# A change to a kernel

A Trainium2 kernel in Tile. Each change is traced through the code before it is run; then its result is given, and at the end why.

## The inputs

From the reference program:

~~~python
D_MODEL = 1024
BATCH = 1
SEQ = 1024
DEPTH = 2
HEAD_DIM = 64
D_MIX = D_MODEL
ATTN_WIDTH = D_MIX // 2
ATTN_Q_HEADS = ATTN_WIDTH // HEAD_DIM
ATTN_KV_HEADS = ATTN_Q_HEADS // 4
ATTN_GROUP = ATTN_Q_HEADS // ATTN_KV_HEADS
KV_WIDTH = ATTN_KV_HEADS * HEAD_DIM
WINDOW = 128
BLOCK = 128
ROPE_THETA = 500000.0
ROT_DIM = HEAD_DIM // 4
GM_WIDTH = D_MIX // 4
GM_HEADS = GM_WIDTH // HEAD_DIM
CHUNK = 128
CONV_CH = D_MIX - ATTN_WIDTH - GM_WIDTH
CONV_WIDTH = 31
CONV_PAD = CONV_WIDTH // 2
D_FF = ((8 * D_MODEL // 3 + 255) // 256) * 256
PLE_DIM = 256
EPS = 1e-6
NEG_INF = -1e30
Q_OFF = 0
K_OFF = Q_OFF + ATTN_WIDTH
V_OFF = K_OFF + KV_WIDTH
GM_OFF = V_OFF + KV_WIDTH
CONV_OFF = GM_OFF + 2 * GM_WIDTH
IN_COLS = CONV_OFF + 2 * CONV_CH
kernel_name = "hymba_style_hybrid_encoder_block"
_first_inputs = setup_inputs
_narrow_inputs = setup_inputs
~~~

The reference program's inputs, by name, type and shape:

~~~text
x: float32 [1, 1024, 1024]
p: float32 [2, 1, 1024, 256]
positions: int32 [1, 1024]
norm_mix_g: float32 [2, 1024]
w_in: float32 [2, 1024, 1792]
q_norm_g: float32 [2, 64]
k_norm_g: float32 [2, 64]
sink: float32 [2, 8]
gm_ln_g: float32 [2, 256]
gm_ln_b: float32 [2, 256]
gm_ws: float32 [2, 4, 128, 128]
gm_bs: float32 [2, 4, 128]
conv_w: float32 [2, 31, 256]
conv_b: float32 [2, 256]
conv_ln_g: float32 [2, 256]
conv_ln_b: float32 [2, 256]
out_norm_g: float32 [2, 1024]
w_out: float32 [2, 1024, 1024]
norm_ffn_g: float32 [2, 1024]
w_gate_up: float32 [2, 1024, 5632]
w_down: float32 [2, 2816, 1024]
ple_norm_g: float32 [2, 1024]
w_ple_gate: float32 [2, 1024, 1024]
w_ple_proj: float32 [2, 256, 1024]
~~~

## The kernel

This version passes the check below. Parts that the changes do not touch are left out, as marked.

~~~python
from contextlib import ExitStack
import concourse.bass as bass
import concourse.tile as tile
from concourse import mybir
from concourse.masks import make_identity
from concourse._compat import with_exitstack
F32 = mybir.dt.float32
F32R = mybir.dt.float32r
I32 = mybir.dt.int32
AF = mybir.ActivationFunctionType
ALU = mybir.AluOpType
AX = mybir.AxisListType
P = 128
S = 1024
D = 1024
NB = S // P
DEPTH = 2
NK = D // P
HD = 64
DFF = 2816
NF = DFF // P
CONV_W = 31
CONV_PAD = 15
PLE = 256
EPS = 1e-6
NEG = -1e30
K_OFF = 512
GU_OFF = 768
GV_OFF = 1024
CA_OFF = 1280
CG_OFF = 1536
INV_FREQ = (1.0, 0.1939227432012558, 0.03760603070259094, 0.007292664609849453,
            0.0014142135623842478, 0.00027424818836152554,
            5.3182957344688475e-05, 1.0313385246263351e-05)
TWO_PI_PARTS = (6.28125, 0.0019350051879882812, 3.019813448190689e-07, 1.0253376273028358e-11)
TWO_PI_ORDER = ((0, 0), (1, 0), (0, 1), (2, 0), (1, 1), (0, 2), (2, 1), (1, 2), (0, 3), (2, 2))
INV_2PI = 0.15915494309189535
MAGIC = 12582912.0
N_U = 38
N_T = 6
FG = 2
PLE_LAG = 2
N_AHEAD = 4
AHEAD = ((0, 1), (2,))
BEHIND = ((3,),)
# ... lines 46 to 56 left out
CONV_RATE = 0.9
CONV_TAIL = 0.9
GM_RATE = 0.8
KV_RATE = 0.6
Q_TICKS = 0
ATT_RATE = 1.3
ATT_LATE = 0.8
ATT_EARLY = 1.2
HALF = (slice(0, 512), slice(512, 1024))
@with_exitstack
def tile_encoder_trunk(ctx: ExitStack, tc: tile.TileContext, x, p, positions, norm_mix_g, w_in,
# ... lines 68 to 71 left out
    cp = ctx.enter_context(tc.tile_pool(name="cp", bufs=1))
    sp = ctx.enter_context(tc.tile_pool(name="sp", bufs=6))
    up = ctx.enter_context(tc.tile_pool(name="up", bufs=N_U))
    tp = ctx.enter_context(tc.tile_pool(name="tp", bufs=N_T))
    wp = ctx.enter_context(tc.tile_pool(name="wp", bufs=3))
    ps_a = ctx.enter_context(tc.tile_pool(name="ps_a", bufs=3, space=bass.MemoryType.PSUM))
    ps_t = ctx.enter_context(tc.tile_pool(name="ps_t", bufs=4, space=bass.MemoryType.PSUM))
    ps_o = ctx.enter_context(tc.tile_pool(name="ps_o", bufs=1, space=bass.MemoryType.PSUM))
    dp = ctx.enter_context(tc.tile_pool(name="dp", bufs=1, space=bass.MemoryType.DRAM))
    uid = [0]
    def nm(s):
        uid[0] += 1
        return f"{s}_{uid[0]}"
    def U(name, dt=F32):
        return up.tile([P, 1024], dt, tag="u", name=nm(name))
    def T(name, dt=F32):
        return tp.tile([P, 512], dt, tag="tmp", name=nm(name))
    def BA():
        return ps_a.tile([P, 512], F32, tag="a", name=nm("pa"))
    def BO():
        return ps_o.tile([P, 512], F32, tag="o", name=nm("po"))
    def BT():
        return ps_t.tile([P, 512], F32, tag="t", name=nm("pt"))
    turn = [0]
    def BU():
        turn[0] = (turn[0] + 1) % 7
        return BT() if turn[0] % 2 else BA()
    def small(n, name="sm"):
        return sp.tile([P, n], F32, tag=f"s{n}", name=nm(name), bufs=28 if n == 4 else 4)
    def f(ap):
        return ap.bitcast(F32)
    def copy_h(dst, src, scale=1.0):
        nc.scalar.activation(dst, src, AF.Copy, scale=scale)
    def sub_l(dst, src, h):
        nc.vector.tensor_tensor(out=dst, in0=src, in1=f(h), op=ALU.subtract)
    def scaled_l(dst, src, col, h):
        nc.vector.scalar_tensor_tensor(out=dst, in0=src, scalar=col, in1=f(h), op0=ALU.mult,
                                       op1=ALU.subtract)
    class Back:
        def __init__(self):
            self.jobs = []
        def add(self, gen, rate):
            self.jobs.append([gen, rate, 0.0])
            return gen
        def rate(self, gen, rate):
            for j in self.jobs:
                if j[0] is gen:
                    j[1] = rate
        def tick(self):
            for j in list(self.jobs):
                j[2] += j[1]
                while j[2] >= 1.0:
                    wait = next(j[0], self)
                    if wait is self:
                        self.jobs.remove(j)
                        break
                    j[2] -= wait or 1.0
        def until(self, gen, cond):
            while not cond() and any(j[0] is gen for j in self.jobs):
                if next(gen, self) is self:
                    self.jobs[:] = [j for j in self.jobs if j[0] is not gen]
        def drain(self, gen=None):
            for j in list(self.jobs):
                if gen is None or j[0] is gen:
                    for _ in j[0]:
                        pass
                    self.jobs.remove(j)
    bg = Back()
    xin = []
    def x_load(c):
        raws = []
        for hb in range(2):
            raw = U("xin").rearrange("p (b m) -> p b m", b=4)
            nc.sync.dma_start(
                out=raw, in_=x[0, hb * 512:(hb + 1) * 512, c * 256:(c + 1) * 256]
                .rearrange("(b q) m -> q b m", q=P))
            raws.append(raw)
        xin.append(raws)
# ... lines 150 to 152 left out
    ident = cp.tile([P, P], F32, name="ident")
    make_identity(nc, ident)
    col_of = {"mix": (0, NK)}
    cols0 = cp.tile([P, 16], F32, name="cols0")
# ... lines 157 to 159 left out
    def col(nme, layer, k):
        b, n = col_of[nme]
        c = b + layer * n + k
        return (cols0 if nme == "mix" else cols1)[:, c:c + 1]
    xd = dp.tile([NK, P, S], F32, name="xd")
    def load_w(src, shape, eng=None, heng=None):
        raw = wp.tile([P, 1024], F32, tag="raw", name=nm("raw"))
        h = wp.tile([P, 1024], F32R, tag="wh", name=nm("wh"))
        l = wp.tile([P, 1024], F32R, tag="wl", name=nm("wl"))
        a, b = shape
        nc.sync.dma_start(out=raw.rearrange("p (a b) -> p a b", a=a), in_=src)
        if heng is None:
            copy_h(h, raw)
        else:
            heng.tensor_copy(out=h, in_=raw)
        (eng or nc.vector).tensor_tensor(out=l, in0=raw, in1=f(h), op=ALU.subtract)
        return (h.rearrange("p (a b) -> p a b", a=a), l.rearrange("p (a b) -> p a b", a=a))
    def rows_of(w, r, n, c, m):
        return w[r:r + n * P, c:c + m].rearrange("(k q) m -> q k m", q=P)
    def step_mm(b, w, hl, first, last):
        wh, wl = w
        nc.tensor.matmul(b, lhsT=wh, rhs=hl[:, 0:512], start=first, stop=False)
        nc.tensor.matmul(b, lhsT=wh, rhs=hl[:, 512:1024], start=False, stop=False)
        nc.tensor.matmul(b, lhsT=wl, rhs=hl[:, 0:512], start=False, stop=last)
    def half_mm(bank, pairs, evac):
        b, n = bank(), len(pairs)
        for i, (w, hl) in enumerate(pairs):
            step_mm(b, w, hl, i == 0, i == n - 1)
            if i % 2 == 1:
                bg.tick()
        evac(b)
    class Norm:
        def __init__(self):
            self.hl = []
            st = U("st")
            self.s, self.bc = st[:, 0:512], st[:, 512:1024]
    def norm_add(n, X, nme, layer):
        m = len(n.hl)
        g = col(nme, layer, m)
        hl = U("hl", F32R)
        copy_h(hl[:, 0:512], X, g)
        scaled_l(hl[:, 512:1024], X, g, hl[:, 0:512])
        n.hl.append(hl)
        add_square(n, X, m)
    def add_square(n, X, m, eng=None):
        if m == 0:
            nc.scalar.activation(n.s, X, AF.Square)
        else:
            sq = T("sq")
            nc.scalar.activation(sq, X, AF.Square)
            (eng or nc.gpsimd).tensor_tensor(out=n.s, in0=n.s, in1=sq, op=ALU.add)
    def rsqrt_cols(dst, src, scale):
        t = small(dst.shape[-1], "ms")
        nc.vector.tensor_scalar(out=t, in0=src, scalar1=scale, scalar2=EPS, op0=ALU.mult,
                                op1=ALU.add)
        nc.gpsimd.tensor_tensor(out=dst, in0=t, in1=mhalf[:, 0:dst.shape[-1]], op=ALU.pow)
    def bcast_rows(r, bank=None):
        ps = (bank or BT)()
        for j in range(4):
            nc.tensor.transpose(ps[:, j * P:(j + 1) * P], r[:, j:j + 1].to_broadcast([P, P]),
                                ident)
        return ps
    def norm_end(n, bank=None):
        norm_stat(n)
        norm_bcast(n, bank)
    def norm_stat(n):
        ps = BO()
        for b in range(4):
            nc.tensor.matmul(ps[:, b:b + 1], lhsT=n.s[:, b * P:(b + 1) * P], rhs=ones, start=True,
                             stop=True)
        n.r = small(4, "rcol")
        rsqrt_cols(n.r, ps[:, 0:4], 1.0 / D)
    def norm_bcast(n, bank=None):
        nc.scalar.copy(n.bc, bcast_rows(n.r, bank))
# ... lines 234 to 237 left out
    ones = cp.tile([P, 1], F32, name="ones")
    nc.vector.memset(ones, 1.0)
    mhalf = cp.tile([P, 32], F32, name="mhalf")
    nc.vector.memset(mhalf, -0.5)
    mask = cp.tile([P, 384], F32, name="mask")
# ... lines 243 to 250 left out
    for nme, src in (("ffn", norm_ffn_g), ("ple", ple_norm_g),
                     ("out", out_norm_g), ("cb", conv_b), ("clg", conv_ln_g),
                     ("clb", conv_ln_b)):
# ... lines 254 to 264 left out
    cols1 = cp.tile([P, n1], F32, name="cols1")
    cols2 = cp.tile([P, 124], F32, name="cols2")
    qkg = cp.tile([P, DEPTH, 2, HD], F32, name="qkg")
    nsink = cp.tile([P, DEPTH, 8], F32, name="nsink")
    psink = cp.tile([P, DEPTH, 8], F32, name="psink")
    cosf = cp.tile([P, NB, 2, 8], F32, name="cosf")
    sinf = cp.tile([P, NB, 2, 8], F32, name="sinf")
# ... lines 272 to 277 left out
    def setup_gen():
# ... lines 279 to 298 left out
        ang, ka, kb, k2, red = (rt[:, i * 64:(i + 1) * 64] for i in range(5))
        v3 = lambda a: a.rearrange("p (b j) -> p b j", j=8)
        def addc(dst, src, c):
            nc.vector.tensor_scalar(out=dst, in0=src, scalar1=c, scalar2=None, op0=ALU.add)
        def reduce(n):
            nc.vector.tensor_copy(out=red, in_=ang)
            for a, b in TWO_PI_ORDER:
                if a < n:
                    nc.vector.scalar_tensor_tensor(out=red, in0=(ka, kb, k2)[a],
                                                   scalar=-TWO_PI_PARTS[b], in1=red, op0=ALU.mult,
                                                   op1=ALU.add)
# ... lines 310 to 317 left out
        yield
        def sin_of(dst, shift):
            reduce(2)
            nc.vector.tensor_scalar(out=k2, in0=red, scalar1=INV_2PI, scalar2=shift, op0=ALU.mult,
# ... lines 322 to 339 left out
    def x_in(m):
        X = U("x0")
        g = col("mix", 0, m)
        for hf, sl in enumerate(HALF):
# ... lines 344 to 349 left out
            scaled_l(hl[:, 512:1024], ps, g, hl[:, 0:512])
            nc.vector.tensor_copy(X[:, sl], ps)
            nrm[hf].hl.append(hl)
            add_square(nrm[hf], X[:, sl], m, nc.vector if m == NK - 1 else None)
        X0.append(X)
    X0 = []
# ... lines 356 to 376 left out
    for layer in range(DEPTH):
        for _ in setup:
# ... lines 379 to 383 left out
        mhl = [[None] * NK for _ in range(2)]
        def merge_out(kt, src, hf):
            g = col("out", layer, kt)
            t = mhl[hf][kt] = U("mhl", F32R)
            copy_h(t[:, 0:512], src, g)
            scaled_l(t[:, 512:1024], src, g, t[:, 0:512])
        glu, acc = [], []
        def taps(c):
# ... lines 392 to 394 left out
            def wcol(t):
                return cols2[:, w0 + 2 * t:w0 + 2 * t + 1]
            nc.vector.tensor_scalar(out=a, in0=glu[c], scalar1=wcol(CONV_PAD),
                                    scalar2=col("cb", layer, c), op0=ALU.mult, op1=ALU.add)
            for t in range(CONV_W):
                d = t - CONV_PAD
                if d == 0:
                    continue
                lo, hi = max(0, -d), S - max(0, d)
                nc.vector.scalar_tensor_tensor(out=a[:, lo:hi], in0=glu[c][:, lo + d:hi + d],
                                               scalar=wcol(t), in1=a[:, lo:hi], op0=ALU.mult,
                                               op1=ALU.add)
                yield
        late_conv = []
        def conv_gen():
# ... lines 410 to 413 left out
            mv = sp.tile([P, 8, 2], F32, tag="cmv", name=nm("cmv"), bufs=1)
            for b2 in range(4):
                ps = BT()
                for b in range(2):
                    tb = b2 * 2 + b
                    for c in range(2):
                        nc.tensor.transpose(ps[:, b * 256 + c * P:b * 256 + (c + 1) * P],
                                            acc[c][:, tb * P:(tb + 1) * P], ident)
                dst = yn[b2 // 2][:, (b2 % 2) * 512:(b2 % 2 + 1) * 512]
                nc.scalar.copy(dst, ps)
                for b in range(2):
                    tb = b2 * 2 + b
                    st = sp.tile([P, 6], F32, tag="cst", name=nm("cst"), bufs=4)
                    nc.vector.bn_stats(out=st, in_=dst[:, b * 256:(b + 1) * 256])
                    nc.vector.bn_aggr(out=mv[:, tb, :], in_=st)
                yield
# ... lines 430 to 432 left out
            for tb in range(NB):
                ysl = yn[tb // 4][:, (tb % 4) * 256:(tb % 4 + 1) * 256]
                nc.vector.tensor_scalar(out=ysl, in0=ysl, scalar1=mv[:, tb, 0:1],
                                        scalar2=r[:, tb:tb + 1], op0=ALU.subtract, op1=ALU.mult)
            yield C2
            oc = acc
            for c in range(2):
                for hb in range(2):
                    ps = BT()
                    for b in range(4):
                        nc.tensor.transpose(ps[:, b * P:(b + 1) * P],
                                            yn[hb][:, b * 256 + c * P:b * 256 + (c + 1) * P], ident)
                    nc.scalar.activation(oc[c][:, hb * 512:(hb + 1) * 512], ps, AF.Silu,
                                         bias=col("clb", layer, c), scale=col("clg", layer, c))
# ... lines 447 to 452 left out
            yield C3
            nc.vector.tensor_tensor(out=sq[0], in0=sq[0], in1=sq[1], op=ALU.add)
            for b in range(NB):
                nc.tensor.matmul(ps[:, b:b + 1], lhsT=sq[0][:, b * P:(b + 1) * P], rhs=ones,
# ... lines 457 to 462 left out
            for hb in range(2):
                bk = bcast_rows(r[:, hb * 4:hb * 4 + 4])
                sl = slice(hb * 512, (hb + 1) * 512)
                for c in range(2):
                    nc.vector.tensor_tensor(out=oc[c][:, sl], in0=oc[c][:, sl], in1=bk,
                                            op=ALU.mult)
                    merge_out(6 + c, oc[c][:, sl], hb)
                    yield
        def in_unit(c0, evac, banks=None):
            if banks:
                for hf, b in enumerate(banks):
                    evac(hf, b)
                return
            wh, wl = load_w(rows_of(w_l, 0, NK, c0, P), (NK, P))
            for hf in range(2):
                half_mm(BA, [((wh[:, k, :], wl[:, k, :]), hl[hf][k]) for k in range(NK)],
                        lambda b: evac(hf, b))
        for c in range(2):
            gs = [T("gs"), T("gs")]
            def ev_gate(hf, b):
                nc.vector.tensor_tensor(out=gs[hf], in0=b, in1=rbc[hf], op=ALU.mult)
                nc.scalar.activation(gs[hf], gs[hf], AF.Sigmoid)
                nc.gpsimd.tensor_tensor(out=gs[hf], in0=gs[hf], in1=rbc[hf], op=ALU.mult)
            in_unit(CG_OFF + c * P, ev_gate, b_first[2 * c] if layer == 0 else None)
            gl = U("glu")
            def ev_val(hf, b):
                nc.vector.tensor_tensor(out=gl[:, HALF[hf]], in0=b, in1=gs[hf], op=ALU.mult)
            in_unit(CA_OFF + c * P, ev_val, b_first[1] if c == 0 and layer == 0 else None)
            glu.append(gl)
            if c == 0:
                conv = bg.add(conv_gen(), CONV_RATE)
        def group(c0, evac):
            eng = nc.gpsimd if layer or c0 != K_OFF else nc.vector
            ws = [load_w(rows_of(w_l, kc * 512, 4, c0, 256), (4, 256), eng)
                  for kc in range(2)]
            for hb in range(2):
                banks = [BA(), BA()]
                for b, kc in ((b0 + b1, kc) for b0 in (0, 2) for kc in range(2) for b1 in range(2)):
                    o = banks[b % 2][:, (b // 2) * 256:(b // 2 + 1) * 256]
                    th, tl = (slice(p0 + b * P, p0 + (b + 1) * P) for p0 in (0, 512))
                    for k in range(4):
                        wh, wl = (t[:, k, :] for t in ws[kc])
                        x_ = hl[hb][kc * 4 + k]
                        nc.tensor.matmul(o, lhsT=x_[:, th], rhs=wh, start=(kc + k == 0),
                                         stop=False)
                        nc.tensor.matmul(o, lhsT=x_[:, th], rhs=wl, start=False, stop=False)
                        nc.tensor.matmul(o, lhsT=x_[:, tl], rhs=wh, start=False,
                                         stop=(kc == 1 and k == 3))
                    bg.tick()
                    if kc == 1:
                        evac(hb, b, o)
        def gather_group(c0, func, name, z=None):
            z = z or [U(name), U(name)]
            def ev(hb, b, bank):
                nc.scalar.activation(z[hb][:, b * 256:(b + 1) * 256], bank, func,
                                     scale=rcol[hb][:, b:b + 1])
            group(c0, ev)
            return z
        wst = U("wst", F32R)
        def gm_weights():
            wsr = U("wsr")
            nc.scalar.dma_start(out=wsr[:, 0:512].rearrange("p (h q) -> p h q", h=4),
                                in_=gm_ws[layer].rearrange("h a b -> a h b"))
            ps = BT()
            for h in range(4):
                nc.tensor.transpose(ps[:, h * P:(h + 1) * P], wsr[:, h * P:(h + 1) * P], ident)
            copy_h(wst[:, 0:512], ps)
            sub_l(wst[:, 512:1024], ps, wst[:, 0:512])
        def gm_gen(zv, late):
            lng = kvt["kd"][:, 0:512].rearrange("p (t c) -> p t c", t=2)
            nc.scalar.dma_start(out=lng[:, 0, :],
                                in_=gm_ln_g[layer:layer + 1, :].to_broadcast([P, 256]))
            nc.scalar.dma_start(out=lng[:, 1, :],
                                in_=gm_ln_b[layer:layer + 1, :].to_broadcast([P, 256]))
            for hb in range(2):
                z3 = zv[hb].rearrange("p (b c) -> p b c", b=4)
                st = sp.tile([P, 4, 6], F32, tag="bst", name=nm("bst"), bufs=2)
                mv = sp.tile([P, 4, 2], F32, tag="bmv", name=nm("bmv"), bufs=2)
# ... lines 541 to 546 left out
                for b in range(4):
                    nc.vector.tensor_scalar(out=z3[:, b, :], in0=z3[:, b, :],
                                            scalar1=mv[:, b, 0:1], scalar2=r[:, b:b + 1],
                                            op0=ALU.subtract, op1=ALU.mult)
                nc.gpsimd.tensor_tensor(out=z3, in0=z3,
                                        in1=lng[:, 0, :].unsqueeze(1).to_broadcast([P, 4, 256]),
                                        op=ALU.mult)
                nc.gpsimd.tensor_tensor(out=z3, in0=z3,
                                        in1=lng[:, 1, :].unsqueeze(1).to_broadcast([P, 4, 256]),
                                        op=ALU.add)
                yield G2
            while not late:
                yield
            zu, = late
            vh, vl = U("gh", F32R), U("gl", F32R)
            gh, gl_ = (t.rearrange("p (b c) -> p b c", b=4) for t in (vh, vl))
            for hb in range(2):
                copy_h(vh, zv[hb])
                sub_l(vl, zv[hb], vh)
                yield G3
                u3 = zu[hb].rearrange("p (b c) -> p b c", b=4)
                for h in range(4):
                    ps = BT()
                    o = ps[:, 0:256]
                    cs = slice(h * HD, (h + 1) * HD)
                    w_h, w_lo = wst[:, h * P:(h + 1) * P], wst[:, 512 + h * P:512 + (h + 1) * P]
                    nc.tensor.matmul(o, lhsT=w_h, rhs=gh[:, :, cs], start=True, stop=False)
                    nc.tensor.matmul(o, lhsT=w_h, rhs=gl_[:, :, cs], start=False, stop=False)
                    nc.tensor.matmul(o, lhsT=w_lo, rhs=gh[:, :, cs], start=False, stop=True)
                    nc.vector.scalar_tensor_tensor(out=u3[:, :, cs],
                                                   in0=o.rearrange("p (b c) -> p b c", b=4),
                                                   scalar=col("gbs", layer, h), in1=u3[:, :, cs],
                                                   op0=ALU.add, op1=ALU.mult)
                    yield
                sq = zv[hb]
# ... lines 582 to 590 left out
                                            scalar1=r[:, b:b + 1], scalar2=None, op0=ALU.mult)
                for ft in range(2):
                    ps = BT()
                    for b in range(4):
                        nc.tensor.transpose(ps[:, b * P:(b + 1) * P],
                                            u3[:, b, ft * P:(ft + 1) * P], ident)
                    merge_out(4 + ft, ps, hb)
                    yield
        rqs = {}
        def head_prep(z4, nh, gi, hb, tmp, kv=None):
            n = 4 * nh
            sq = tmp[:, 0:n * HD]
            nc.scalar.activation(sq.rearrange("p (b h d) -> p b h d", b=4, d=HD), z4, AF.Square)
            ss = small(n, "ss")
            nc.vector.tensor_reduce(out=ss, in_=sq.rearrange("p (a d) -> p a d", d=HD), axis=AX.X,
                                    op=ALU.add)
            r = small(n, "hr")
            rsqrt_cols(r, ss, 1.0 / HD)
            yield H1
            if gi == 0:
                rqs[kv, hb] = r
            else:
                nc.vector.tensor_tensor(
                    out=z4, in0=z4,
                    in1=r.rearrange("p (b h) -> p b h", b=4).unsqueeze(3)
                    .to_broadcast([P, 4, nh, HD]), op=ALU.mult)
            g = qkg[:, layer, gi, :].unsqueeze(1).to_broadcast([P, nh, HD])
            for b in range(4):
                nc.gpsimd.tensor_tensor(out=z4[:, b], in0=z4[:, b], in1=g, op=ALU.mult)
            yield H2
            t1 = tmp[:, 0:n * 16].rearrange("p (b h d) -> p b h d", b=4, d=16)
            t2 = tmp[:, 512:512 + n * 16].rearrange("p (b h d) -> p b h d", b=4, d=16)
            cs = cosf[:, hb * 4:hb * 4 + 4].rearrange("p b t j -> p b (t j)")
            sn = sinf[:, hb * 4:hb * 4 + 4]
            nc.gpsimd.tensor_tensor(out=t1, in0=z4[:, :, :, 0:16],
                                    in1=cs.unsqueeze(2).to_broadcast([P, 4, nh, 16]), op=ALU.mult)
            for t in range(2):
                nc.gpsimd.tensor_tensor(
                    out=t2[:, :, :, t * 8:(t + 1) * 8],
                    in0=z4[:, :, :, (1 - t) * 8:(2 - t) * 8],
                    in1=sn[:, :, t, :].unsqueeze(2).to_broadcast([P, 4, nh, 8]), op=ALU.mult)
            nc.gpsimd.tensor_tensor(out=z4[:, :, :, 0:16], in0=t1, in1=t2, op=ALU.add)
            yield H3
        kvt = {}
        def kv_gen(zkv):
            vh, vl = U("vh", F32R), U("vl", F32R)
            khh = [U("khh", F32R) for _ in range(2)]
            kll = U("kll", F32R)
            tmp, kdt = U("tmp"), U("kd")
            kvt.update(vh=vh, vl=vl, khh=khh, kll=kll, tmp=tmp, kd=kdt)
            for hb in range(2):
                z4 = zkv[hb].rearrange("p (b c) -> p b c", b=4)
                vv = z4[:, :, 128:256]
                vhs = vh[:, hb * 512:(hb + 1) * 512].rearrange("p (b c) -> p b c", b=4)
                vls = vl[:, hb * 512:(hb + 1) * 512].rearrange("p (b c) -> p b c", b=4)
                copy_h(vhs, vv)
                sub_l(vls, vv, vhs)
                kn = z4[:, :, 0:128].rearrange("p b (h d) -> p b h d", d=HD)
                yield from head_prep(kn, 2, 1, hb, tmp)
                kl = tmp
                kd = kdt.bitcast(F32R).rearrange("p (b h t d) -> p b h t d", b=4, h=2, t=2)
                kl = kl[:, 0:512].rearrange("p (b h d) -> p b h d", b=4, h=2)
                for h in range(2):
                    copy_h(kd[:, :, h], kn[:, :, h].unsqueeze(2).to_broadcast([P, 4, 2, HD]))
                sub_l(kl, kn, kd[:, :, :, 0, :])
                yield
                for i, dst in enumerate((khh[0], khh[1], kll)):
                    ps = BT()
                    for b in range(4):
                        src = f(kd[:, b, i]) if i < 2 else kl[:, b]
                        nc.tensor.transpose(ps[:, b * P:(b + 1) * P],
                                            src.rearrange("p t d -> p (t d)"), ident)
                    copy_h(dst[:, hb * 512:(hb + 1) * 512], ps)
                    yield
        def q_gen(kv):
            for hb in range(2):
                yield from head_prep(zqs[kv][hb].rearrange("p (b h d) -> p b h d", b=4, d=HD), 4, 0,
                                     hb, kvt["tmp"], kv)
        zqs = [None, None]
        ro = {}
        merged = set()
        dens = {}
        qts = {}
        def q_split(kv, b2):
            src = zqs[kv][b2 // 2].rearrange("p (b h d) -> p b h d", b=4, d=HD)
            src = src[:, (b2 % 2) * 2:(b2 % 2) * 2 + 2]
            qs = U("qs", F32R)
            q5 = qs.rearrange("p (b h t d) -> p b h t d", b=2, h=4, t=2)
            nc.vector.tensor_copy(out=q5[:, :, :, kv, :], in_=src)
            nc.gpsimd.tensor_tensor(out=q5[:, :, :, 1 - kv, :], in0=src,
                                    in1=f(q5[:, :, :, kv, :]), op=ALU.subtract)
            yield
            qt = U("qt", F32R)
            for b in range(2):
                ps = BT()
                for h in range(4):
                    nc.tensor.transpose(ps[:, h * P:(h + 1) * P],
                                        f(q5[:, b, h]).rearrange("p t d -> p (t d)"), ident)
                nc.vector.tensor_copy(out=qt[:, b * 512:(b + 1) * 512], in_=ps)
                yield
            qts[kv, b2] = qt
        def span(b):
            lo, hi = max(b - 1, 0), min(b + 1, NB - 1)
            return lo, hi - lo + 1
        class Att:
            def __init__(self, kv, b):
                self.kv, self.b = kv, b
                self.lo, self.nk = span(b)
                self.W = self.nk * P
                self.hs = slice(kv * 4, kv * 4 + 4)
            def begin(self):
                self.mx = small(4, "mx")
                self.sc = [U("sc")[:, 0:768].rearrange("p (g k) -> p g k", g=2)
                           for _ in range(2)]
            def s(self, g):
                return self.sc[g // 2][:, g % 2, 0:self.W]
            def score(self, g):
                kv, b, W = self.kv, self.b, self.W
                ks = slice(self.lo * P, self.lo * P + W)
                mo = (self.lo - (b - 1)) * P
                hr = slice(kv * HD, (kv + 1) * HD)
                ps = BT()
                lq = qts[kv, b // 2][:, (b % 2) * 512 + g * P:(b % 2) * 512 + (g + 1) * P]
                nc.tensor.matmul(ps[:, 0:W], lhsT=lq, rhs=kvt["khh"][kv][:, ks],
                                 start=True, stop=False)
                nc.tensor.matmul(ps[:, 0:W], lhsT=lq[hr], rhs=kvt["kll"][hr, ks],
                                 start=False, stop=True)
                nc.vector.tensor_tensor_reduce(out=self.s(g), in0=ps[:, 0:W],
                                               in1=mask[:, mo:mo + W], scale=1.0, scalar=-3.0e38,
                                               op0=ALU.add, op1=ALU.max,
                                               accum_out=self.mx[:, g:g + 1])
            def peak(self):
                hb, b4 = self.b // 4, self.b % 4
                if hb not in dens:
                    dens[hb] = (sp.tile([P, 4, 8], F32, tag="den", name=nm("den"), bufs=2),
                                sp.tile([P, 4, 8], F32, tag="es", name=nm("es"), bufs=2))
                self.nmx = small(4, "nmx")
                self.den, self.es = (t[:, b4, self.hs] for t in dens[hb])
                self.rq = rqs[self.kv, hb][:, b4 * 4:b4 * 4 + 4]
                nc.vector.tensor_tensor(out=self.mx, in0=self.mx, in1=self.rq, op=ALU.mult)
                nc.vector.scalar_tensor_tensor(out=self.nmx, in0=self.mx, scalar=-1.0,
                                               in1=nsink[:, layer, self.hs], op0=ALU.mult,
                                               op1=ALU.min)
                nc.vector.tensor_tensor(out=self.es, in0=self.nmx, in1=psink[:, layer, self.hs],
                                        op=ALU.add)
            def exp(self, g):
                nc.scalar.activation(self.s(g), self.s(g), AF.Exp, bias=self.nmx[:, g:g + 1],
                                     scale=self.rq[:, g:g + 1], accum_out=self.den[:, g:g + 1])
                if g == 3:
                    nc.scalar.activation(self.es, self.es, AF.Exp)
            def turn(self, kb):
                if kb >= self.nk:
                    return
                if kb == 0:
                    self.pT = {}
                ps = BT()
                for g in range(4):
                    nc.tensor.transpose(ps[:, g * P:(g + 1) * P],
                                        self.sc[g // 2][:, g % 2, kb * P:(kb + 1) * P], ident)
                pT = self.pT[kb] = U("pT", F32R)
                copy_h(pT[:, 0:512], ps)
                sub_l(pT[:, 512:1024], ps, pT[:, 0:512])
            def value(self, kb):
                if kb >= self.nk:
                    return
                if kb == 0:
                    self.po = BO()
                vh, vl, po, pT = kvt["vh"], kvt["vl"], self.po, self.pT.pop(kb)
                vs = slice((self.lo + kb) * P + self.kv * HD, (self.lo + kb) * P + (self.kv + 1) * HD)
                nc.tensor.matmul(po[0:HD, :], lhsT=vh[:, vs], rhs=pT[:, 0:512],
                                 start=(kb == 0), stop=False)
                nc.tensor.matmul(po[0:HD, :], lhsT=vh[:, vs], rhs=pT[:, 512:1024],
                                 start=False, stop=False)
                nc.tensor.matmul(po[0:HD, :], lhsT=vl[:, vs], rhs=pT[:, 0:512],
                                 start=False, stop=(kb == self.nk - 1))
            def out(self):
                kv, b = self.kv, self.b
                if (kv, b // 4) not in ro:
                    ro[kv, b // 4] = U("ro")
                r4 = ro[kv, b // 4].rearrange("p (t b q) -> p t b q", t=2, b=4)
                p4 = self.po.rearrange("p (t e q) -> p t e q", t=2, e=2)
                for e in range(2):
                    nc.scalar.copy(r4[e * HD:(e + 1) * HD, :, b % 4, :], p4[0:HD, :, e, :])
        def merge_attn(hb):
            den, es = dens[hb]
            rd = sp.tile([P, 4, 8], F32, tag="rd", name=nm("rd"), bufs=2)
            nc.vector.tensor_tensor(out=den, in0=den, in1=es, op=ALU.add)
            nc.vector.reciprocal(out=rd, in_=den)
            fx = [U("fx") for _ in range(2)]
            for b2 in range(2):
                nc.vector.tensor_copy(out=fx[b2].rearrange("p (b h d) -> p b h d", b=2, d=HD),
                                      in_=rd[:, b2 * 2:b2 * 2 + 2].unsqueeze(3)
                                      .to_broadcast([P, 2, 8, HD]))
            yield
            os = [ro[kt // 2, hb][:, (kt % 2) * 512:(kt % 2 + 1) * 512] for kt in range(4)]
            s, t = T("as"), T("at")
            for kt, o in enumerate(os):
                ps = BT()
                for b in range(4):
                    c0 = (b % 2) * 512 + kt * P
                    nc.tensor.transpose(ps[:, b * P:(b + 1) * P], fx[b // 2][:, c0:c0 + P], ident)
                nc.vector.tensor_tensor(out=o, in0=o, in1=ps, op=ALU.mult)
                nc.scalar.activation(t if kt else s, o, AF.Square)
                if kt:
                    nc.gpsimd.tensor_tensor(out=s, in0=s, in1=t, op=ALU.add)
                yield
            ps = BT()
            for b in range(4):
                nc.tensor.matmul(ps[:, b:b + 1], lhsT=s[:, b * P:(b + 1) * P], rhs=ones,
                                 start=True, stop=True)
            r = small(4, "ar")
            rsqrt_cols(r, ps[:, 0:4], 1.0 / 512)
            yield
            ps = bcast_rows(r)
            for kt, o in enumerate(os):
                nc.vector.tensor_tensor(out=o, in0=o, in1=ps, op=ALU.mult)
                merge_out(kt, o, hb)
                if kt == 3:
                    merged.add(hb)
                yield
        def att_gen():
            items = [Att(kv, b) for hb in range(2) for kv in range(2)
                     for b in range(hb * 4, hb * 4 + 4)]
            n = len(items)
            side, merging = [], []
            def at(i):
                return items[i] if 0 <= i < n else None
            def aside():
                while side:
                    if next(side[0], bg) is bg:
                        side.pop(0)
                    else:
                        break
            yield from q_split(0, 0)
            for t in range(n + 3):
                while zqs[at(t + 1).kv if at(t + 1) else 0] is None:
                    yield
                x, y, z, w = at(t), at(t - 1), at(t - 2), at(t - 3)
                nx = at(t + 1)
                if nx and nx.b % 2 == 0:
                    side.insert(0, q_split(nx.kv, nx.b // 2))
                if x:
                    x.begin()
# ... lines 834 to 875 left out
                if nx and nx.b % 2 == 0:
                    while (nx.kv, nx.b // 2) not in qts:
                        aside()
                for g_ in list(merging):
# ... lines 880 to 884 left out
        zkv = gather_group(K_OFF, AF.Copy, "zkv")
        kvg = bg.add(kv_gen(zkv), KV_RATE)
        late = []
        zv = gather_group(GV_OFF, AF.Gelu, "zv")
        bg.drain(kvg)
        gm = bg.add(gm_gen(zv, late), GM_RATE)
        late.append(gather_group(GU_OFF, AF.Gelu, "zu"))
        zqs[0] = gather_group(0, AF.Copy, "zq")
        for _ in q_gen(0):
            for _ in range(Q_TICKS):
                bg.tick()
        att = bg.add(att_gen(), ATT_EARLY)
        zqs[1] = gather_group(256, AF.Copy, "zq", zkv)
        late_conv.append(1)
        for _ in q_gen(1):
# ... lines 900 to 903 left out
        X = [[None] * NK for _ in range(2)]
        nrm = [Norm(), Norm()]
        def wo_first():
            for mp in range(4):
                wh, wl = load_w(rows_of(w_out[layer], 512, 4, mp * 256, 256), (4, 256), nc.gpsimd,
                                nc.vector)
                for m in (2 * mp, 2 * mp + 1):
                    cs = slice((m % 2) * P, (m % 2 + 1) * P)
                    xr = wp.tile([P, 1024], F32, tag="raw", name=nm("xr"))
                    nc.sync.dma_start(out=xr, in_=xd[m])
                    for hf, sl in enumerate(HALF):
                        def ev(b):
                            nc.vector.tensor_tensor(out=xr[:, sl], in0=b, in1=xr[:, sl],
                                                    op=ALU.add)
                        half_mm(BA, [((wh[:, k, cs], wl[:, k, cs]), mhl[hf][4 + k])
                                     for k in range(4)], ev)
                    nc.sync.dma_start(out=xd[m], in_=xr)
        def wo_second(hf):
# ... lines 922 to 925 left out
            for mp in range(4):
                wh, wl = load_w(rows_of(w_out[layer], 0, 4, mp * 256, 256), (4, 256), nc.gpsimd,
                                nc.vector)
                xp = xps[mp]
                for m in (2 * mp, 2 * mp + 1):
                    cs = slice((m % 2) * P, (m % 2 + 1) * P)
                    xo = X[hf][m] = xp[:, m % 2]
                    def ev(b):
                        nc.vector.tensor_tensor(out=xo, in0=b, in1=xo, op=ALU.add)
                    half_mm(BA, [((wh[:, k, cs], wl[:, k, cs]), mhl[hf][k]) for k in range(4)], ev)
                    norm_add(nrm[hf], xo, "ffn", layer)
            norm_end(nrm[hf])
        nx = [None, None]
        def gate_up(fi, halves, bank, eng):
            acts, s = {}, {}
            def ff_unit(c0, evac):
                wh, wl = load_w(rows_of(w_gate_up[layer], 0, NK, c0, P), (NK, P), eng, eng and nc.vector)
                for hf in halves:
                    half_mm(bank, [((wh[:, k, :], wl[:, k, :]), nrm[hf].hl[k]) for k in range(NK)],
                            lambda b: evac(hf, b))
            def ev_gate(hf, b):
                t = s[hf] = T("sg")
                bc = nrm[hf].bc
                nc.vector.tensor_tensor(out=t, in0=b, in1=bc, op=ALU.mult)
                nc.scalar.activation(t, t, AF.Silu)
                nc.gpsimd.tensor_tensor(out=t, in0=t, in1=bc, op=ALU.mult)
            def ev_up(hf, b):
                t = s[hf]
                a = acts[hf] = U("act", F32R)
                nc.vector.tensor_tensor(out=t, in0=b, in1=t, op=ALU.mult)
                copy_h(a[:, 0:512], t)
                sub_l(a[:, 512:1024], t, a[:, 0:512])
            ff_unit(fi * P, ev_gate)
            ff_unit(DFF + fi * P, ev_up)
            return acts
        def down(fs, acts, halves, bank, eng, last):
# ... lines 962 to 965 left out
            for m in range(NK):
                cs = slice(m * P, (m + 1) * P)
                for hf in halves:
                    xo = X[hf][m]
                    def ev(b):
                        nc.vector.tensor_tensor(out=xo, in0=b, in1=xo, op=ALU.add)
                    half_mm(bank, [((wh[:, 0, cs], wl[:, 0, cs]), a[hf])
                                   for (wh, wl), a in zip(ws, acts)], ev)
# ... lines 974 to 976 left out
        def ffn(fs, halves, bank=BU, eng=None, last=()):
            acts = [gate_up(fi, halves, bank, eng) for fi in fs]
            flush()
            pend.append((fs, acts, halves, bank, eng, last))
        def flush():
            if pend:
                a = pend.pop()
                down(*a)
                for hf in a[-1]:
                    norm_end(nx[hf], BO)
# ... lines 987 to 990 left out
        for fs in AHEAD:
            ffn(fs, (0,), BA, nc.gpsimd)
        bg.drain()
        flush()
# ... lines 995 to 998 left out
        for f0 in rest:
            ffn(range(f0, min(f0 + FG, NF)), (0, 1), last=(0,) if f0 == rest[-1] else ())
        for f0 in range(0, N_AHEAD, FG):
            ffn(range(f0, min(f0 + FG, N_AHEAD)), (1,), last=(1,) if f0 + FG >= N_AHEAD else ())
        pT = [[U("pT2", F32R) for _ in range(2)] for _ in range(2)]
        for hf in range(2):
            raw = wp.tile([P, 1024], F32, tag="raw", name=nm("pin"))
# ... lines 1006 to 1008 left out
            for c in range(2):
                ps = BT()
                for b in range(4):
                    nc.tensor.transpose(ps[:, b * P:(b + 1) * P], r3[:, b, c * P:(c + 1) * P],
                                        ident)
                t = pT[hf][c]
                copy_h(t[:, 0:512], ps)
                sub_l(t[:, 512:1024], ps, t[:, 0:512])
        flush()
        pw = []
        for c in range(2):
            raw = wp.tile([P, 1024], F32, tag="raw", name=nm("praw"))
            nc.sync.dma_start(out=raw, in_=w_ple_proj[layer, c * P:(c + 1) * P, :])
            ph, pl = U("pwh", F32R), U("pwl", F32R)
            copy_h(ph, raw)
            sub_l(pl, raw, ph)
            pw.append((ph, pl))
        last = layer == DEPTH - 1
        nrm = [None, None]
        def ple(hf):
# ... lines 1029 to 1032 left out
            def finish(m, xo, cs):
# ... lines 1034 to 1039 left out
                for b in range(4):
                    nc.tensor.transpose(ps[:, b * P:(b + 1) * P], xo[:, b * P:(b + 1) * P], ident)
                nc.scalar.copy(o, ps)
                nc.sync.dma_start(out=out[0, hf * 512:(hf + 1) * 512, cs]
                                  .rearrange("(b q) m -> q b m", q=P),
                                  in_=o.rearrange("p (b m) -> p b m", b=4))
            for m in range(NK):
                wh, wl = load_w(rows_of(w_ple_gate[layer], 0, NK, m * P, P), (NK, P))
                s = T("sg")
                cs = slice(m * P, (m + 1) * P)
                xo = X[hf][m]
                def ev_gate(b):
                    nc.vector.tensor_tensor(out=s, in0=b, in1=n.bc, op=ALU.mult)
                    nc.scalar.activation(s, s, AF.Sigmoid)
                def ev_proj(b):
                    nc.vector.tensor_tensor(out=s, in0=b, in1=s, op=ALU.mult)
                bank = BA if last else BU
                half_mm(bank, [((wh[:, k, :], wl[:, k, :]), n.hl[k]) for k in range(NK)], ev_gate)
                half_mm(bank, [((pw[c][0][:, cs], pw[c][1][:, cs]), pT[hf][c]) for c in range(2)],
# ... lines 1059 to 1070 left out
_INS = ['x', 'p', 'positions', 'norm_mix_g', 'w_in', 'q_norm_g', 'k_norm_g', 'sink', 'gm_ln_g',
        'gm_ln_b', 'gm_ws', 'gm_bs', 'conv_w', 'conv_b', 'conv_ln_g', 'conv_ln_b', 'out_norm_g',
        'w_out', 'norm_ffn_g', 'w_gate_up', 'w_down', 'ple_norm_g', 'w_ple_gate', 'w_ple_proj']
_OUTS = [((1, S, D), 'float32')]
def kernel(**inputs):
# ... lines 1076 to 1082 left out
    for name in _INS:
        a = _np.ascontiguousarray(inputs[name])
        arrays[f"in_{name}_dram"] = a
        args.append(nc.dram_tensor(f"in_{name}_dram", a.shape, _mybir.dt.from_np(a.dtype),
                                   kind="ExternalInput").ap())
    for i, (shape, dtype) in enumerate(_OUTS):
        dt = _mybir.dt.from_np(_np.dtype(dtype))
        args.append(nc.dram_tensor(f"out_{i}_dram", shape, dt, kind="ExternalOutput").ap())
# ... lines 1091 to 1095 left out
~~~

## The check

Each version is built for the chip and then run in the instruction-level simulator with its race detector on. The run must end, and the outputs must be finite and agree with the reference within bounds. A version can fail by a data race, a semaphore race, a deadlock, NaN or inf, wrong values, a read of memory that it has not written, or a refusal by the build. The simulator fills memory that was never written with NaN and refuses most reads of bytes that still belong to an earlier tile. Tile gives a tile its slot at its first write; tiles of one tag take their slots in the order in which the code first writes them, while other ready work may be reordered; a deadlock over slots is found when the kernel is built.

## Change 1, to the kernel above

~~~diff
--- before.py
+++ after.py
@@ -633,34 +633,31 @@
             yield H3
         kvt = {}
         def kv_gen(zkv):
-            vh, vl = U("vh", F32R), U("vl", F32R)
+            vhl = [U("vhl", F32R) for _ in range(2)]
             khh = [U("khh", F32R) for _ in range(2)]
-            kll = U("kll", F32R)
+            kll = [U("kll", F32R) for _ in range(2)]
             tmp, kdt = U("tmp"), U("kd")
-            kvt.update(vh=vh, vl=vl, khh=khh, kll=kll, tmp=tmp, kd=kdt)
+            kvt.update(vhl=vhl, khh=khh, kll=kll, tmp=tmp, kd=kdt)
             for hb in range(2):
                 z4 = zkv[hb].rearrange("p (b c) -> p b c", b=4)
-                vv = z4[:, :, 128:256]
-                vhs = vh[:, hb * 512:(hb + 1) * 512].rearrange("p (b c) -> p b c", b=4)
-                vls = vl[:, hb * 512:(hb + 1) * 512].rearrange("p (b c) -> p b c", b=4)
-                copy_h(vhs, vv)
-                sub_l(vls, vv, vhs)
+                vv = z4[:, :, 128:256].rearrange("p b (h d) -> p b h d", d=HD)
+                v5 = vhl[hb].rearrange("p (b h t d) -> p b h t d", b=4, h=2, t=2)
+                copy_h(v5[:, :, :, 0, :], vv)
+                sub_l(v5[:, :, :, 1, :], vv, v5[:, :, :, 0, :])
                 kn = z4[:, :, 0:128].rearrange("p b (h d) -> p b h d", d=HD)
                 yield from head_prep(kn, 2, 1, hb, tmp)
-                kl = tmp
-                kd = kdt.bitcast(F32R).rearrange("p (b h t d) -> p b h t d", b=4, h=2, t=2)
-                kl = kl[:, 0:512].rearrange("p (b h d) -> p b h d", b=4, h=2)
+                kd = kdt.rearrange("p (b h t d) -> p b h t d", b=4, h=2, t=2)
+                for t in range(2):
+                    nc.gpsimd.tensor_copy(out=kd[:, :, :, t, :], in_=kn)
+                yield
+                sl = slice(hb * 512, (hb + 1) * 512)
                 for h in range(2):
-                    copy_h(kd[:, :, h], kn[:, :, h].unsqueeze(2).to_broadcast([P, 4, 2, HD]))
-                sub_l(kl, kn, kd[:, :, :, 0, :])
-                yield
-                for i, dst in enumerate((khh[0], khh[1], kll)):
                     ps = BT()
                     for b in range(4):
-                        src = f(kd[:, b, i]) if i < 2 else kl[:, b]
                         nc.tensor.transpose(ps[:, b * P:(b + 1) * P],
-                                            src.rearrange("p t d -> p (t d)"), ident)
-                    copy_h(dst[:, hb * 512:(hb + 1) * 512], ps)
+                                            kd[:, b, h].rearrange("p t d -> p (t d)"), ident)
+                    copy_h(khh[h][:, sl], ps)
+                    sub_l(kll[h][:, sl], ps, khh[h][:, sl])
                     yield
         def q_gen(kv):
             for hb in range(2):
@@ -674,19 +671,16 @@
         def q_split(kv, b2):
             src = zqs[kv][b2 // 2].rearrange("p (b h d) -> p b h d", b=4, d=HD)
             src = src[:, (b2 % 2) * 2:(b2 % 2) * 2 + 2]
-            qs = U("qs", F32R)
-            q5 = qs.rearrange("p (b h t d) -> p b h t d", b=2, h=4, t=2)
-            nc.vector.tensor_copy(out=q5[:, :, :, kv, :], in_=src)
-            nc.gpsimd.tensor_tensor(out=q5[:, :, :, 1 - kv, :], in0=src,
-                                    in1=f(q5[:, :, :, kv, :]), op=ALU.subtract)
-            yield
             qt = U("qt", F32R)
+            lr = slice((1 - kv) * HD, (2 - kv) * HD)
             for b in range(2):
                 ps = BT()
                 for h in range(4):
                     nc.tensor.transpose(ps[:, h * P:(h + 1) * P],
-                                        f(q5[:, b, h]).rearrange("p t d -> p (t d)"), ident)
-                nc.vector.tensor_copy(out=qt[:, b * 512:(b + 1) * 512], in_=ps)
+                                        src[:, b, h].unsqueeze(1).to_broadcast([P, 2, HD]), ident)
+                q_ = qt[:, b * 512:(b + 1) * 512]
+                copy_h(q_, ps)
+                sub_l(q_[lr], ps[lr], q_[lr])
                 yield
             qts[kv, b2] = qt
         def span(b):
@@ -708,12 +702,11 @@
                 kv, b, W = self.kv, self.b, self.W
                 ks = slice(self.lo * P, self.lo * P + W)
                 mo = (self.lo - (b - 1)) * P
-                hr = slice(kv * HD, (kv + 1) * HD)
                 ps = BT()
                 lq = qts[kv, b // 2][:, (b % 2) * 512 + g * P:(b % 2) * 512 + (g + 1) * P]
                 nc.tensor.matmul(ps[:, 0:W], lhsT=lq, rhs=kvt["khh"][kv][:, ks],
                                  start=True, stop=False)
-                nc.tensor.matmul(ps[:, 0:W], lhsT=lq[hr], rhs=kvt["kll"][hr, ks],
+                nc.tensor.matmul(ps[:, 0:W], lhsT=lq, rhs=kvt["kll"][kv][:, ks],
                                  start=False, stop=True)
                 nc.vector.tensor_tensor_reduce(out=self.s(g), in0=ps[:, 0:W],
                                                in1=mask[:, mo:mo + W], scale=1.0, scalar=-3.0e38,
@@ -755,22 +748,24 @@
                     return
                 if kb == 0:
                     self.po = BO()
-                vh, vl, po, pT = kvt["vh"], kvt["vl"], self.po, self.pT.pop(kb)
-                vs = slice((self.lo + kb) * P + self.kv * HD, (self.lo + kb) * P + (self.kv + 1) * HD)
-                nc.tensor.matmul(po[0:HD, :], lhsT=vh[:, vs], rhs=pT[:, 0:512],
-                                 start=(kb == 0), stop=False)
-                nc.tensor.matmul(po[0:HD, :], lhsT=vh[:, vs], rhs=pT[:, 512:1024],
-                                 start=False, stop=False)
-                nc.tensor.matmul(po[0:HD, :], lhsT=vl[:, vs], rhs=pT[:, 0:512],
-                                 start=False, stop=(kb == self.nk - 1))
+                kb_ = self.lo + kb
+                po, pT = self.po, self.pT.pop(kb)
+                v = kvt["vhl"][kb_ // 4][:, (kb_ % 4) * 256 + self.kv * P:][:, 0:P]
+                nc.tensor.matmul(po, lhsT=v, rhs=pT[:, 0:512], start=(kb == 0), stop=False)
+                nc.tensor.matmul(po, lhsT=v, rhs=pT[:, 512:1024], start=False,
+                                 stop=(kb == self.nk - 1))
             def out(self):
                 kv, b = self.kv, self.b
                 if (kv, b // 4) not in ro:
                     ro[kv, b // 4] = U("ro")
-                r4 = ro[kv, b // 4].rearrange("p (t b q) -> p t b q", t=2, b=4)
+                r4 = ro[kv, b // 4].rearrange("p (t b q) -> p t b q", t=2, b=4)[:, :, b % 4, :]
                 p4 = self.po.rearrange("p (t e q) -> p t e q", t=2, e=2)
-                for e in range(2):
-                    nc.scalar.copy(r4[e * HD:(e + 1) * HD, :, b % 4, :], p4[0:HD, :, e, :])
+                lo_, hi_ = slice(0, HD), slice(HD, P)
+                t3 = T("ot")[:, 0:256].rearrange("p (t q) -> p t q", t=2)
+                nc.scalar.copy(t3[lo_], p4[hi_, :, 0, :])
+                nc.scalar.copy(r4[hi_], p4[lo_, :, 1, :])
+                nc.vector.tensor_tensor(out=r4[lo_], in0=p4[lo_, :, 0, :], in1=t3[lo_], op=ALU.add)
+                nc.vector.tensor_tensor(out=r4[hi_], in0=p4[hi_, :, 1, :], in1=r4[hi_], op=ALU.add)
         def merge_attn(hb):
             den, es = dens[hb]
             rd = sp.tile([P, 4, 8], F32, tag="rd", name=nm("rd"), bufs=2)
~~~

### Trace

1. Hunks in order.
 - `kv_gen`: `vh`, `vl` become two `vhl` tiles with layout (b h t d), t=0 high and t=1 low. `kll` becomes two tiles. `kd` is a plain F32 copy of k, doubled over t, made on gpsimd. The high/low split moves after the transpose. Tag "u" goes from 7 to 8 lasting tiles.
 - `q_split`: `qs` is gone. The transposes read a broadcast `src`, then `copy_h` and a half-partition `sub_l` fill `qt`.
 - `score`: the second matmul uses all 128 rows and `kll[kv]`.
 - `value`: two matmuls into the whole of `po`, with 128 columns of `vhl`.
 - `out`: adds the two partition halves through a new `T("ot")`.

2. Layout of `vhl`. For hb=0, `v5[:, b, h, 0, :]` starts at 256b+128h and the low part 64 further on. `value` takes `(kb_ % 4) * 256 + self.kv * P`, 128 wide, from tile `kb_ // 4`. Block 0, kv=0 gives 0:128; block 5, kv=1 gives tile 1, 384:512; block 7, kv=1 gives 896:1024. Each is exactly [high 64 | low 64] of one head. All 1024 columns are written by the two statements per hb, as F32R outputs. Reads of `v5[:, :, :, 0, :]` by the subtract follow the `copy_h`, and Tile tracks that dependency.

3. Does `kd` get written before the transposes? `tensor_copy(out=kd[:, :, :, t, :], in_=kn)` for t=0,1 covers [P,4,2,2,64], all 1024 columns. Both sides are SBUF, so gpsimd is legal. `kd[:, b, h]` is contiguous and merges to 128 columns, F32 against the F32 `ident`. After transposing, rows 0:64 and 64:128 both hold head h. `khh[h][:, sl]` and `kll[h][:, sl]` are filled for both halves of S. The subtract takes one PSUM input and one SBUF input, within VectorE's limit of one PSUM tensor.

4. Who else uses the old names? `gm_gen` reads `kvt["kd"][:, 0:512]`, and the key remains, still F32 storage. Its DMAs overwrite `kd` only after `bg.drain(kvg)` in code order, so Tile adds the write-after-read wait. `q_gen` uses `kvt["tmp"]`, also kept. `kvt["vh"]` and `kvt["vl"]` have no printed reader left; the unprinted lines are not guessed at.

5. `q_split` arithmetic. For kv=0, `lr` is 64:128; for kv=1 it is 0:64. `ps` holds q on both halves. `copy_h(q_, ps)` writes rounded q on all 128 rows. `sub_l(q_[lr], ps[lr], q_[lr])` replaces the `lr` rows by q minus the rounded q, in place, element for element. Start partitions agree in PSUM and SBUF. Thus the kv half is high and the other low, as before. The ACT read and the DVE read of the same bank are ordered by Tile, and the second also depends on the first's write.

6. Is the transpose operand legal? `src[:, b, h].unsqueeze(1).to_broadcast([P, 2, HD])` has a zero step and then a unit step; dim 0 remains the partition. `bcast_rows` already transposes a zero-step operand, but one of two dimensions. The three-dimensional shape cannot be merged. The Trainium skill's SBUF page describes operands as a start address with step/count pairs of up to four dimensions, so the machine can encode it. Whether the builder checks the rank is not printed. This stays a residual risk, not a finding.

7. `score`. lhsT `lq` is [128,128], rhs `khh[kv]` is [128,W]: (qh+ql)·kh. The second adds (qh+ql)·kl, since both halves of `kll[kv]` hold the low part. The earlier version dropped ql·kl; the result is slightly more exact. W is 256 at block 0 or 7 and 384 in the middle, inside one bank.

8. `value`. `po` is [128,512]: rows 0:64 are vh·p, rows 64:128 vl·p. First trip kb=0 has start=True on the first matmul and covers all four quadrants; the others accumulate. At b=0, nk=2 and stop falls on kb=1; in the middle nk=3. Only one group is open in that bank, so the has_written rule of the Trainium skill's PSUM page is met.

9. `out`. `p4` splits 512 columns as t,e,q. For e=0: `t3[lo_]` takes `p4[hi_, :, 0]`, then `r4[lo_] = p4[lo_, :, 0] + t3[lo_]`. For e=1: `r4[hi_]` takes `p4[lo_, :, 1]`, then `p4[hi_, :, 1]` is added. Both give vh·p + vl·p on the right partitions. Shapes are [64,2,128] throughout. ScalarE moving between partition halves was already done by the removed copy into `r4[e * HD:(e + 1) * HD...]`. Only written rows of `ot` are read. No VectorE instruction has two SBUF tensor inputs here, so quadrant mismatch does not arise.

10. Does `T("ot")` jam the six "tmp" slots? Each is written and last read inside one `out`. `merge_attn` holds at most two and a gate unit at most two, so one slot always returns without needing another.

11. Do the 38 "u" slots jam? The lasting set grows by one `kll`, while each `q_split` loses a `qs`. Around the first `zq` evacuation: hl 16, kv 8, zkv 2, zv 2, zu 2, wst 1, gh/gl 2, conv about 4, giving 37; the two `zq` tiles make 39. Can the full pool free itself? The remaining conv taps write into `acc`, already placed. The gm matmuls write PSUM and `zu`, already placed, and free `gh`, `gl`, `wst`. Both transposes of `zu[hb]` go to PSUM before `mhl` needs a slot, so `zu[hb]` can be freed first. The last group reads hl and writes `zkv`, needing no slot. So this point waits but does not lock.

12. Later, during `wo_second`, attention may still hold `sc`, `pT` and `ro` while `kll` costs one slot more with no `qs` to offset it. How far attention is by then depends on unprinted lines of `att_gen` and `wo_second`; no cycle follows from the printed ones.

13. Weighing: layouts, partitions, PSUM groups and first writes all agree. The riskiest new access is the rank-three broadcast read in `q_split`, whose order of 128 columns is closed by `.to_broadcast([P, 2, HD])` matching `khh`'s doubled rows. Behind it stands slot pressure from the extra `kll`. The forecast is a pass, with deadlock over slots or a build refusal as the smaller possibilities.

Verdict before the run: it passes the check (chance of passing: 72 in 100).

### Result

The version was refused by the build.

~~~text
AssertionError: matmul: the stationary operand (lhsT) lowers to [[1024, 128], [0, 2], [1, 64]], which must be a [K, M] pattern with exactly one free dimension (got 3 dims including the partition dim); slice or rearrange lhsT so its free dims merge (the compiler back end: "RHS AP can only have one free dimension")
  line 511, in group: bg.tick()
  line 124, in tick: wait = next(j[0], self)
  line 819, in att_gen: yield from q_split(0, 0)
  line 679, in q_split: nc.tensor.transpose(ps[:, h * P:(h + 1) * P],
~~~

## Trying a fix

Step 6 of the trace located this: it left open whether the builder takes the operand `src[:, b, h].unsqueeze(1).to_broadcast([P, 2, HD])`. The message prints it as `[[1024, 128], [0, 2], [1, 64]]`; steps 0 and 1 cannot merge into one free dimension. A repair must give the transpose 128 contiguous doubled columns, as `kd` does, without another "u" tile.

~~~diff
--- before.py
+++ after.py
@@ -675,8 +675,11 @@
             lr = slice((1 - kv) * HD, (2 - kv) * HD)
             for b in range(2):
+                qd = T("qd")
+                q4 = qd.rearrange("p (h t d) -> p h t d", h=4, t=2)
+                for t in range(2):
+                    nc.gpsimd.tensor_copy(out=q4[:, :, t, :], in_=src[:, b])
                 ps = BT()
                 for h in range(4):
-                    nc.tensor.transpose(ps[:, h * P:(h + 1) * P],
-                                        src[:, b, h].unsqueeze(1).to_broadcast([P, 2, HD]), ident)
+                    nc.tensor.transpose(ps[:, h * P:(h + 1) * P], qd[:, h * P:(h + 1) * P], ident)
                 q_ = qt[:, b * 512:(b + 1) * 512]
                 copy_h(q_, ps)
~~~

Two copies fill all 4·2·64 = 512 columns of `qd`, and each head's 128 columns form one free dimension holding the same head twice. `qt` therefore keeps its intended values. The new load is on the six "tmp" slots; each `qd` returns after four transposes, beside `ot`, `as`, `at` and the gate tiles. A deadlock over "u" slots, hidden so far because the build stopped at the start of attention, is the larger risk. Chance of passing: 76 in 100.

The patched version passed the check.

The pass confirms that the patched operand builds and that neither the "tmp" nor the "u" slots deadlock; the patched version was not run on a chip. The patch cures the fault and gives up the transpose straight from `src`: each `b` now costs two gpsimd copies and a `qd` tile. "A repair must give [...] without another "u" tile" overstates: no run showed that such a tile fails, and the removed `qs` was one. Its "128 contiguous doubled columns" overstates too: the message asks only for exactly one free dimension.

## Why change 1 failed

The deciding rule comes from the build's message, which attributes it to the compiler back end: a stationary operand is a [K, M] pattern with one free dimension. Before the change `qs` protected these lines, since its two halves lay side by side in memory.

On a chip. The build refuses this version, so no program exists and nothing reaches a chip.

The trace in hindsight. Step 6 reached the right operand and stated the deciding fact, "The three-dimensional shape cannot be merged". It then concluded that the machine can encode the operand, because the SBUF page of the Trainium skill gives operands step/count pairs of up to four dimensions, and kept only the builder's check as a residual risk. That is the general operand layout; it does not follow that a stationary operand may use them all.

Step 13 rightly called this read the riskiest new access, but it settled only the order of the 128 columns and ranked a build refusal among the smaller possibilities. Column order concerns values, not legality.

The printed code held a warning. The removed transpose carried `.rearrange("p t d -> p (t d)")`, and the new transpose of `kd[:, b, h]` keeps it, while the `q_split` line drops it. The operand `r[:, j:j + 1].to_broadcast([P, P])` in `bcast_rows` has one free dimension, so it was no precedent, as step 6 itself noted.

Step 11 misread one order: in the `ft` loop of `gm_gen`, the `merge_out` call for `ft` = 0, which takes an `mhl` tile, stands before the transposes for `ft` = 1, so the code does not place both sets of transposes of `zu[hb]` before `mhl` needs a slot. This did not cause the refusal.

The refused build stopped before it could test the slot counts of steps 10 and 11. The patched version passed with the extra `kll` tile in place and one more user of the "tmp" slots, so the slots did not deadlock there.

To carry over. When a change replaces a stored, doubled operand of a TensorE transpose or matmul by a broadcast view, write out the stationary operand's step/count pairs and check that the free dimensions merge into one; a step of 0 outside a run of step 1 does not.
